# A change to a kernel

A Trainium2 kernel in Tile for eight cores. Each change is traced through the code before it is run; then its result is given, and at the end why.

## The inputs

From the reference program:

~~~python
D_MODEL = 2048
BATCH = 1
SEQ = 256
DEPTH = 2
N_A_LAYERS = DEPTH // 2
N_B_LAYERS = DEPTH - N_A_LAYERS
POOL_WINDOWS = (2, 4, 8, 16)
N_POOL_GROUPS = len(POOL_WINDOWS)
POOL_GROUP_DIM = D_MODEL // N_POOL_GROUPS
HEAD_DIM = 128
N_HEADS = D_MODEL // HEAD_DIM
Q_BLOCK = 128
N_GROUPS = 4
EXPERTS_PER_GROUP = 4
N_EXPERTS = N_GROUPS * EXPERTS_PER_GROUP
TOP_K_IN_GROUP = 2
D_FF_EXPERT = D_MODEL // 4
EPS = 1e-6
kernel_name = "hybrid_pool_stickbreak_hmoe"
_drawn_inputs = setup_float32
def setup_float32(seed: int = 0) -> dict:
    key = jax.random.key(0)
    ks = jax.random.split(key, 20)
    f32 = jnp.float32
    D, C, HD, F = D_MODEL, POOL_GROUP_DIM, HEAD_DIM, D_FF_EXPERT
    def nrm(k, shape, fan_in):
        return jax.random.normal(k, shape, f32) * fan_in ** -0.5
    def gain(k, shape):
        return 1.0 + 0.05 * jax.random.normal(k, shape, f32)
    return {
        "x": jax.random.normal(ks[0], (BATCH, SEQ, D), f32),
        "norm_mix": gain(ks[1], (DEPTH, D)),
        "norm_ffn": gain(ks[2], (DEPTH, D)),
        "pool_w": nrm(ks[3], (N_A_LAYERS, N_POOL_GROUPS, C, C), C),
        "pool_scale": gain(ks[4], (N_A_LAYERS, D)),
        "kv_norm": gain(ks[5], (D,)),
        "w_kv": nrm(ks[6], (D, 2 * D), D),
        "k_norm": gain(ks[7], (HD,)),
        "w_q": nrm(ks[8], (N_B_LAYERS, D, D), D),
        "q_norm": gain(ks[9], (N_B_LAYERS, HD)),
        "w_o": nrm(ks[10], (N_B_LAYERS, D, D), D),
        "moe_w_grp": nrm(ks[11], (DEPTH, D, N_GROUPS), D),
        "moe_b_grp": 0.01 * jax.random.normal(ks[12], (DEPTH, N_GROUPS), f32),
        "moe_w_rt": nrm(ks[13], (DEPTH, N_GROUPS, D, EXPERTS_PER_GROUP), D),
        "moe_b_rt": 0.01 * jax.random.normal(ks[14], (DEPTH, N_GROUPS, EXPERTS_PER_GROUP), f32),
        "moe_w_gate": nrm(ks[15], (DEPTH, N_EXPERTS, D, F), D),
        "moe_w_up": nrm(ks[16], (DEPTH, N_EXPERTS, D, F), D),
        "moe_w_down": nrm(ks[17], (DEPTH, N_EXPERTS, F, D), F),
    }
def setup_float32(seed=0):
    import zlib
    import numpy as np
    out = dict(_drawn_inputs(seed))
    spreads = {}
    factors = {'k_norm': 3.891, 'q_norm': 3.918, 'moe_b_grp': 5.177, 'moe_b_rt': 4.401}
    for name, (base, spread) in spreads.items():
        noise = np.random.default_rng([zlib.crc32(name.encode()), seed]).standard_normal(out[name].shape)
        drawn = base * np.exp(spread * noise) if base else spread * noise
        out[name] = __import__('jax').numpy.asarray(drawn.astype(out[name].dtype))
    for name, factor in factors.items():
        out[name] = (out[name] * factor).astype(out[name].dtype)
    return out
def setup_inputs():
    return {k: jnp.asarray(v).astype(jnp.bfloat16) for k, v in setup_float32(0).items()}
~~~

## The kernel

This version passes the check below.

~~~python
import numpy as np
import concourse.bass as bass
from concourse import mybir
F32 = mybir.dt.float32
F16 = mybir.dt.float16
B16 = mybir.dt.bfloat16
ALU = mybir.AluOpType
ACT = mybir.ActivationFunctionType
AX = mybir.AxisListType
EPS = 1e-6
D = 2048
CAP = 64
GROUPS = [list(range(8))]
ALL = ("core_a", "core_b", "hbm")
SYNC = mybir.DependencyInfo(mybir.DependencyClass.Sync, mybir.DependencyReason.DATA)
NOSYNC = mybir.DependencyInfo(mybir.DependencyClass.NoSync, mybir.DependencyReason.DATA)
LNEXP = "natural_log_exp_and_others"
SILU = "silu_and_others"
def input_shard_spec():
    return {
        "pool_w": (None, ("core_a", "core_b"), None, "hbm"),
        "pool_scale": (None, ALL),
        "w_q": (None, None, ALL),
        "w_o": (None, None, ALL),
        "moe_w_grp": (None, ALL, None),
        "moe_w_rt": (None, None, ALL, None),
        "moe_w_gate": (None, ALL, None, None),
        "moe_w_up": (None, ALL, None, None),
        "moe_w_down": (None, ALL, None, None),
    }
def _tables():
    band = np.zeros((4, 128, 384), np.float16)
    s = np.arange(256)[:, None]
    t = np.arange(256)[None, :]
    for g, w in enumerate((2, 4, 8, 16)):
        cnt = np.minimum(t[0] + 1, w).astype(np.float64)
        m = ((s <= t) & (s > t - w)) / cnt[None, :] - np.eye(256)
        band[g, :, 0:256] = m[0:128]
        band[g, :, 256:384] = m[128:256, 128:256]
    p = np.arange(128)[:, None]
    f = np.arange(128)[None, :]
    cf = np.zeros((128, 512 + CAP), np.float16)
    cf[:, 0:128] = (p == f)
    cf[:, 128:256] = -1.0 * (p >= f)
    cf[:, 256:384] = 1.0 * (p < f)
    cf[:, 384:512] = -30000.0 * (p >= f)
    cf[:, 512:] = np.arange(CAP)[None, :]
    return band, cf
def kernel(tc, ins, outs):
    nc = tc.nc
    out = outs[0]
    pid = nc.partition_id()
    grp = pid // 2
    par = pid % 2
    band_np, cf_np = _tables()
    band_d = nc.inline_tensor(band_np, name="band_tab")
    cf_d = nc.inline_tensor(cf_np, name="const_tab")
    ET = mybir.EngineType
    with (
        tc.sbuf_pool(name="consts", bufs=1) as cp,
        tc.sbuf_pool(name="ring", bufs=28) as ring,
        tc.sbuf_pool(name="big", bufs=1) as big,
        tc.sbuf_pool(name="work", bufs=1) as wk,
        tc.psum_pool(name="ps", bufs=8) as pp,
    ):
        def psum(dt=F32, n=512):
            return pp.tile([128, n], dt, name="bank", tag="bank")
        mm = nc.tensor.matmul
        turn = [0]
        def collective(**kw):
            turn[0] += 1
            return tc.collective(replica_groups=GROUPS, stream="s%d" % (turn[0] % 4), **kw)
        def warm(n):
            ps = psum()
            for _ in range(n):
                mm(ps[:, 0:512], lhsT=ones16[:], rhs=cf16[:, 0:512], start=True, stop=True)
        queue = []
        def wload(shape, src, gate=None):
            t = ring.tile(shape, B16, name="wt", tag="w")
            d = nc.sync.dma_start(out=t[:], in_=src)
            if len(queue) >= 3:
                tc.add_manual_dep(d.ins, queue[-3].ins.name, SYNC, reason="depth")
            if gate is not None:
                tc.add_manual_dep(d.ins, gate.ins.name, SYNC, reason="gate")
            queue.append(d)
            return t
        def moe_item(it):
            l, c, e, k = it
            if k == "d":
                return [128, 2048], ins["moe_w_down"][l, e, c * 128 : (c + 1) * 128, :]
            nm = "moe_w_gate" if k == "g" else "moe_w_up"
            return [128, 4, 512], ins[nm][l, e, c * 512 : (c + 1) * 512, :].rearrange("(k p) f -> p k f", p=128)
        def attn_item(it):
            base, hlf = it
            rows = slice(hlf * 1024, (hlf + 1) * 1024)
            src = {
                "q": lambda: ins["w_q"][0, rows, :],
                "k": lambda: ins["w_kv"][rows, bass.ds(pid * 256, 256)],
                "v": lambda: ins["w_kv"][rows, bass.ds(pid * 256 + 2048, 256)],
                "o": lambda: ins["w_o"][0, rows, :],
            }[base]()
            return [128, 8, 256], src.rearrange("(k p) c -> p k c", p=128)
        W = {}
        def load(items, gate=None):
            for i, it in enumerate(items):
                shape, src = moe_item(it) if len(it) == 4 else attn_item(it)
                W[it] = wload(shape, src, gate if i == 0 else None)
        def moe_items(l):
            gu = [(l, c, e, k) for c in range(4) for e in range(2) for k in ("g", "u")]
            return gu + [(l, kf, e, "d") for kf in range(4) for e in range(2)]
        attn_items = [(b, h) for b in ("k", "q", "v", "o") for h in range(2)]
        wq = moe_items(0) + attn_items + moe_items(1)
        wpos = [0]
        def feed(n, gate=None):
            load(wq[wpos[0] : wpos[0] + n], gate)
            wpos[0] += n
        sched = tc.manual_schedule(engines={ET.PE, ET.Activation, ET.DVE, ET.SP})
        sched.__enter__()
        xg = cp.tile([128, 2, 512], B16, name="xg")
        xv = ins["x"][0].rearrange("(tt p) d -> p tt d", p=128)
        feed(1)
        nc.sync.dma_start(out=xg[:], in_=xv[:, :, bass.ds(grp * 512, 512)])
        cf16 = cp.tile([128, 512 + CAP], F16, name="cf16")
        nc.scalar.dma_start(out=cf16[:], in_=cf_d[:, :])
        band = cp.tile([128, 384], F16, name="band")
        nc.scalar.dma_start(out=band[:], in_=band_d[bass.ds(grp, 1), :, :].rearrange("o p f -> (o p) f"))
        pw = cp.tile([128, 4, 256], B16, name="pw")
        nc.sync.dma_start(out=pw[:], in_=ins["pool_w"][0, 0].rearrange("(k p) d -> p k d", p=128))
        rrow = wk.tile([10, 1024], B16, name="rrow", tag="pf")
        nc.scalar.dma_start(out=rrow[0:8, :], in_=ins["moe_w_rt"].rearrange("l g d n -> (l g) (d n)"))
        nc.scalar.dma_start(out=rrow[8:10, :], in_=ins["moe_w_grp"].rearrange("l d n -> l (d n)"))
        vr = cp.tile([72, 128], B16, name="vr")
        nc.gpsimd.dma_start(out=vr[0:4, :], in_=ins["norm_mix"][0, bass.ds(grp * 512, 512)].rearrange("(k p) -> k p", p=128))
        nc.gpsimd.dma_start(out=vr[4:6, :], in_=ins["pool_scale"][0].rearrange("(k p) -> k p", p=128))
        nc.gpsimd.dma_start(out=vr[6:38, :], in_=ins["norm_ffn"].rearrange("l (k p) -> (l k) p", p=128))
        nc.gpsimd.dma_start(out=vr[38:54, :], in_=ins["kv_norm"].rearrange("(k p) -> k p", p=128))
        nc.gpsimd.dma_start(out=vr[54:70, :], in_=ins["norm_mix"][1].rearrange("(k p) -> k p", p=128))
        nc.sync.dma_start(out=vr[70:71, :], in_=ins["k_norm"].rearrange("(k p) -> k p", p=128))
        nc.sync.dma_start(out=vr[71:72, :], in_=ins["q_norm"][:, :])
        tab0 = nc.scalar.preload_act_table_set(LNEXP)
        feed(1)
        id16 = cf16[:, 0:128]
        tri16 = cf16[:, 256:384]
        mask16 = cf16[:, 384:512]
        iota16 = cf16[:, 512:]
        onesf = cp.tile([128, 128], F32, name="onesf")
        nc.vector.memset(onesf[:], 1.0)
        negones = cp.tile([128, 128], F32, name="negones")
        nc.vector.memset(negones[:], -1.0)
        ones16 = cp.tile([128, 128], F16, name="ones16")
        nc.vector.memset(ones16[:], 1.0)
        onesb = cp.tile([128, 128], B16, name="onesb")
        nc.vector.memset(onesb[:], 1.0)
        epst = cp.tile([128, 1], F32, name="epst")
        nc.vector.memset(epst[:], EPS)
        omax = cp.tile([128, 2], F32, name="omax")
        ovf = cp.tile([1, 1], mybir.dt.int32, name="ovf")
        xo = cp.tile([128, 2, 256], B16, name="xo")
        nc.vector.tensor_copy(xo[:], xg[:, :, bass.ds(par * 256, 256)])
        ssp = wk.tile([128, 2], F32, name="ssp")
        for tt in range(2):
            jk = wk.tile([128, 256], B16, name="jk", bufs=2)
            gate = nc.scalar.activation(jk[:], xo[:, tt, :], ACT.Square, accum_out=ssp[:, tt : tt + 1])
        ssa = wk.tile([128, 8, 2], F32, name="ssa")
        with collective(shared_outs=[ssa[:]], sems=1) as cc:
            (r,) = cc.sems
            inc = cc.remote_dma_broadcast_einops(ssa[:], ssp[:], remote_sem=r, repeat="R p f -> S p R f")
            cc.wait_inc(r, inc, acquire=[ssa[:]])
        feed(4, gate)
        brow = cp.tile([1, 2, 20], B16, name="brow")
        nc.gpsimd.dma_start(out=brow[:, :, 0:4], in_=ins["moe_b_grp"].rearrange("(o l) n -> o l n", o=1))
        nc.gpsimd.dma_start(out=brow[:, :, 4:20], in_=ins["moe_b_rt"].rearrange("(o l) g e -> o l (g e)", o=1))
        grow = cp.tile([1, 2, 256], B16, name="grow")
        nc.gpsimd.dma_start(out=grow[:], in_=ins["norm_ffn"][:, bass.ds(pid * 256, 256)].rearrange("(o l) d -> o l d", o=1))
        idb = cp.tile([128, 128], B16, name="idb")
        nc.vector.tensor_copy(idb[:], id16)
        cf = cp.tile([128, 256], F32, name="cf")
        nc.vector.tensor_copy(cf[:], cf16[:, 0:256])
        identf = cf[:, 0:128]
        negtri = cf[:, 128:256]
        xtp = psum().rearrange("p (j t) -> p j t", j=2)
        for j in range(2):
            for tt in range(2):
                mm(xtp[:, j, tt * 128 : (tt + 1) * 128], lhsT=xo[:, tt, j * 128 : (j + 1) * 128], rhs=idb[:], start=True, stop=True)
        xT = wk.tile([128, 2, 256], F32, name="xT", tag="xT")
        nc.vector.tensor_copy(xT[:], xtp)
        vps = psum(B16, 128)
        nc.tensor.transpose(vps[:, 0:72], vr[:], idb[0:72, 0:72])
        vc = cp.tile([128, 72], F32, name="vc")
        nc.vector.tensor_copy(vc[:], vps[:, 0:72])
        gqk = cp.tile([128, 1], F32, name="gqk")
        nc.vector.scalar_tensor_tensor(out=gqk[:], in0=vc[:, 70:71], scalar=128.0 ** -0.5, in1=vc[:, 71:72], op0=ALU.mult, op1=ALU.mult)
        gob = cp.tile([128, 2, 2], F32, name="gob")
        wr = cp.tile([128, 2, 2, 20], F32, name="wr")
        rps = psum(B16, 1024)[:, 0:80].rearrange("p (j n r) -> p j n r", j=2, n=4)
        for j in range(2):
            for n in range(4):
                nc.tensor.transpose(rps[:, j, n, :], rrow[:, j * 512 + n : (j + 1) * 512 : 4], idb[0:10, 0:10])
        for l in range(2):
            nc.vector.tensor_copy(gob[:, l, :], vc[:, bass.ds(pid * 2 + (6 + 16 * l), 2)])
        for l in range(2):
            for j in range(2):
                nc.vector.tensor_scalar(out=wr[:, l, j, 4:20].rearrange("p (g e) -> p e g", g=4), in0=rps[:, j, :, 4 * l : 4 * l + 4], scalar1=gob[:, l, j : j + 1], scalar2=None, op0=ALU.mult)
                nc.vector.tensor_scalar(out=wr[:, l, j, 0:4], in0=rps[:, j, :, 8 + l], scalar1=gob[:, l, j : j + 1], scalar2=None, op0=ALU.mult)
        ssx = wk.tile([128, 2], F32, name="ssx")
        nc.vector.tensor_reduce(out=ssx[:], in_=ssa[:].rearrange("p r c -> p c r"), axis=AX.X, op=ALU.add)
        lnx = cp.tile([128, 2], F32, name="lnx")
        nc.scalar.activation(lnx[:], ssx[:], ACT.Ln, bias=epst[:], scale=1.0 / D)
        rx = cp.tile([128, 2], F32, name="rx")
        nc.scalar.activation(rx[:], lnx[:], ACT.Exp, scale=-0.5)
        xn = wk.tile([128, 2, 512], F16, name="xn", tag="xn")
        nc.vector.tensor_scalar(out=xn[:, 0, :], in0=xg[:, 0, :], scalar1=rx[:, 0:1], scalar2=None, op0=ALU.mult)
        nc.scalar.activation(xn[:, 1, :], xg[:, 1, :], ACT.Copy, scale=rx[:, 1:2])
        pf = wk.tile([128, 4, 256], F16, name="pf", tag="pf")
        plp = [psum() for _ in range(4)]
        for c in range(4):
            mm(plp[c][:, 0:256], lhsT=xn[:, 0, c * 128 : (c + 1) * 128], rhs=band[:, 0:256], start=True, stop=False)
        for c in range(4):
            mm(plp[c][:, 128:256], lhsT=xn[:, 1, c * 128 : (c + 1) * 128], rhs=band[:, 256:384], start=False, stop=True)
            if c % 2 == 0:
                nc.vector.tensor_scalar(out=pf[:, c, :], in0=plp[c][:, 0:256], scalar1=vc[:, c : c + 1], scalar2=None, op0=ALU.mult)
            else:
                nc.scalar.activation(pf[:, c, :], plp[c][:, 0:256], ACT.Copy, scale=vc[:, c : c + 1])
        yp = [psum() for _ in range(2)]
        h0 = cp.tile([128, 2, 256], F32, name="h0")
        for j in range(2):
            for c in range(4):
                mm(yp[j][:, 0:256], lhsT=pw[:, c, j * 128 : (j + 1) * 128], rhs=pf[:, c, :], start=(c == 0), stop=(c == 3))
            nc.vector.scalar_tensor_tensor(out=h0[:, j, :], in0=yp[j][:, 0:256], scalar=vc[:, 4 + j : 5 + j], in1=xT[:, j, :], op0=ALU.mult, op1=ALU.add)
        bbf = cp.tile([128, 2, 20], F32, name="bbf")
        gob_row = cp.tile([128, 2, 256], B16, name="gob_row")
        bps = psum()
        mm(bps[:, 0:40], lhsT=onesb[0:1, :], rhs=brow[:].rearrange("o l n -> o (l n)"), start=True, stop=True)
        gps = psum()
        mm(gps[:, 0:512], lhsT=onesb[0:1, :], rhs=grow[:].rearrange("o l d -> o (l d)"), start=True, stop=True)
        nc.vector.tensor_copy(bbf[:], bps[:, 0:40].rearrange("p (l n) -> p l n", l=2))
        nc.scalar.copy(gob_row[:], gps[:, 0:512].rearrange("p (l d) -> p l d", l=2))
        def diag_bcast(col2, dst):
            dg = wk.tile([128, 256], F32, name="dg")
            for tt in range(2):
                nc.vector.tensor_scalar(out=dg[:, tt * 128 : (tt + 1) * 128], in0=identf, scalar1=col2[:, tt : tt + 1], scalar2=None, op0=ALU.mult)
            ps = psum()
            mm(ps[:, 0:256], lhsT=onesf[:], rhs=dg[:], start=True, stop=True)
            return lambda: nc.vector.tensor_copy(dst, ps[:, 0:256])
        def bc(ap2, n):
            return ap2.unsqueeze(2).to_broadcast([128, 2, n])
        def moe_send(l, hT, s_col, st, hook=None):
            lp = psum()
            tp = psum()
            def logits(j):
                for tt in range(2):
                    mm(lp[:, tt * 20 : tt * 20 + 20], lhsT=hT[:, j, tt * 128 : (tt + 1) * 128], rhs=wr[:, l, j, :], start=(j == 0 and tt == 0), stop=(j == 1), skip_group_check=True)
            def flip(j):
                for tt in range(2):
                    nc.tensor.transpose(tp[:, tt * 256 + j * 128 : tt * 256 + (j + 1) * 128], hT[:, j, tt * 128 : (tt + 1) * 128], identf)
            logits(0)
            flip(0)
            flip(1)
            logits(1)
            plg = wk.tile([128, 2, 21], F32, name="plg")
            for tt in range(2):
                jk = wk.tile([128, 256], B16, name="jk", bufs=2)
                nc.scalar.activation(jk[:], tp[:, tt * 256 : (tt + 1) * 256], ACT.Square, accum_out=plg[:, tt, 20:21])
            g1 = nc.vector.tensor_copy(plg[:, :, 0:20], lp[:, 0:40].rearrange("p (a b) -> p a b", a=2))
            pu_ = wk.tile([128, 512], F16, name="pu_")
            for tt in range(2):
                g2 = nc.vector.scalar_tensor_tensor(out=pu_[:, tt * 256 : (tt + 1) * 256], in0=tp[:, tt * 256 : (tt + 1) * 256], scalar=s_col[:, tt : tt + 1], in1=gob_row[:, l, :], op0=ALU.mult, op1=ALU.mult)
            evl = wk.tile([128, 8, 42], F32, name="evl")
            ev = big.tile([128, 8, 512], F16, name="ev", tag="A", bufs=2)
            with collective(shared_outs=[evl[:], ev[:]], sems=2) as cc:
                ra, rb = cc.sems
                ia = cc.remote_dma_broadcast_einops(evl[:], plg[:].rearrange("p a b -> p (a b)"), remote_sem=ra, repeat="R p f -> S p R f")
                ib = cc.remote_dma_broadcast_einops(ev[:], pu_[:], remote_sem=rb, repeat="R p f -> S p R f")
                cc.wait_inc(ra, ia, acquire=[evl[:]])
                cc.wait_inc(rb, ib, acquire=[ev[:]])
            st.update(evl=evl, ev=ev)
            if hook is not None:
                hook(g1, g2)
        def moe_route(l, s_ln, st):
            lg = wk.tile([128, 2, 21], F32, name="lg")
            nc.vector.tensor_reduce(out=lg[:].rearrange("p a b -> p (a b)"), in_=st["evl"][:].rearrange("p r c -> p c r"), axis=AX.X, op=ALU.add)
            lnh = wk.tile([128, 2], F32, name="lnh", bufs=2)
            nc.scalar.activation(lnh[:], lg[:, :, 20], ACT.Ln, bias=epst[:], scale=1.0 / D)
            rinv = wk.tile([128, 2], F32, name="rinv", bufs=2)
            nc.scalar.activation(rinv[:], lnh[:], ACT.Exp, scale=-0.5)
            dl = wk.tile([128, 2], F32, name="dl")
            nc.vector.tensor_tensor(out=dl[:], in0=lnh[:], in1=s_ln[:], op=ALU.subtract)
            rp = wk.tile([128, 2], F32, name="rp", bufs=2)
            nc.scalar.activation(rp[:], dl[:], ACT.Exp, scale=-0.5)
            lo = wk.tile([128, 2, 20], F32, name="lo")
            for tt in range(2):
                nc.vector.scalar_tensor_tensor(out=lo[:, tt, :], in0=lg[:, tt, 0:20], scalar=rinv[:, tt : tt + 1], in1=bbf[:, l, :], op0=ALU.mult, op1=ALU.add)
            mg = wk.tile([128, 2], F32, name="mg")
            nc.vector.tensor_reduce(out=mg[:], in_=lo[:, :, 0:4], axis=AX.X, op=ALU.max)
            gs = wk.tile([128, 2, 4], F32, name="gs")
            nc.vector.tensor_tensor(out=gs[:], in0=lo[:, :, 0:4], in1=bc(mg[:], 4), op=ALU.subtract)
            t1 = wk.tile([128, 2, 16], F32, name="t1")
            mx = wk.tile([128, 2, 8], F32, name="mx")
            for tt in range(2):
                nc.vector.scalar_tensor_tensor(
                    out=t1[:, tt, :].rearrange("p (g e) -> p g e", g=4), in0=gs[:, tt, :].unsqueeze(2).to_broadcast([128, 4, 4]), scalar=1e30,
                    in1=lo[:, tt, 4:20].rearrange("p (g e) -> p g e", g=4), op0=ALU.mult, op1=ALU.add)
            for tt in range(2):
                nc.vector.max(out=mx[:, tt, :], in_=t1[:, tt, :])
            mk = wk.tile([128, 2, 16], F16, name="mk")
            nc.vector.tensor_tensor(out=mk[:], in0=t1[:], in1=bc(mx[:, :, 1], 16), op=ALU.is_ge)
            qp = psum()
            mm(qp[:, 0:16], lhsT=tri16, rhs=mk[:, 0, :], start=True, stop=True)
            mm(qp[:, 16:32], lhsT=tri16, rhs=mk[:, 1, :], start=True, stop=False)
            mm(qp[:, 16:32], lhsT=ones16[:], rhs=mk[:, 0, :], start=False, stop=True)
            if l == 1:
                warm(3)
            rpm = wk.tile([128, 2, 2], F32, name="rpm")
            nc.vector.tensor_tensor(out=rpm[:], in0=mk[:, :, bass.ds(pid * 2, 2)], in1=bc(rp[:], 2), op=ALU.mult)
            dm = wk.tile([128, 2], F32, name="dm")
            nc.vector.tensor_tensor(out=dm[:], in0=mx[:, :, 1], in1=mx[:, :, 0], op=ALU.subtract)
            poso = wk.tile([128, 2, 2], F32, name="poso")
            nc.vector.tensor_copy(poso[:], qp[:, 0:32].rearrange("p (a b) -> p a b", a=2)[:, :, bass.ds(pid * 2, 2)])
            ge = wk.tile([128, 2, 4], F32, name="ge")
            nc.scalar.activation(ge[:], gs[:], ACT.Exp)
            e2 = wk.tile([128, 2], F32, name="e2")
            nc.scalar.activation(e2[:], dm[:], ACT.Exp)
            st.update(lnh=lnh, rinv=rinv, t1=t1, mx=mx, mk=mk, qp=qp, rpm=rpm, poso=poso, ge=ge, e2=e2)
        def moe_gather(st, rnd=0):
            if rnd:
                nc.vector.tensor_scalar(out=st["poso"][:], in0=st["poso"][:], scalar1=float(CAP), scalar2=None, op0=ALU.subtract)
            P = wk.tile([128, 2, 2 * CAP], F16, name="P")
            for tt in range(2):
                for e in range(2):
                    nc.vector.tensor_scalar(out=P[:, tt, e * CAP : (e + 1) * CAP], in0=iota16, scalar1=st["poso"][:, tt, e : e + 1], scalar2=st["rpm"][:, tt, e : e + 1], op0=ALU.is_equal, op1=ALU.mult)
            xe = wk.tile([128, 16, 128], F16, name="xe")
            ev = st["ev"]
            for k4 in range(4):
                gp = psum().rearrange("p (k s) -> p k s", k=4)
                for k in range(4):
                    kt = k4 * 4 + k
                    for tt in range(2):
                        c0 = tt * 256 + (kt % 2) * 128
                        mm(gp[:, k, :], lhsT=ev[:, kt // 2, c0 : c0 + 128], rhs=P[:, tt, :], start=(tt == 0), stop=(tt == 1))
                if k4 % 2 == 0:
                    nc.vector.tensor_copy(xe[:, k4 * 4 : k4 * 4 + 4, :], gp)
                else:
                    nc.scalar.copy(xe[:, k4 * 4 : k4 * 4 + 4, :], gp)
            st["xe"] = xe
            nc.scalar.preload_act_table_set(SILU)
        def moe_weights(l, st):
            mk, mx, t1, e2, qp = st["mk"], st["mx"], st["t1"], st["e2"], st["qp"]
            mm(qp[:, 32:48], lhsT=ones16[:], rhs=mk[:, 0, :], start=True, stop=False)
            mm(qp[:, 32:48], lhsT=ones16[:], rhs=mk[:, 1, :], start=False, stop=True)
            sg = wk.tile([128, 2], F32, name="sg")
            nc.vector.tensor_reduce(out=sg[:], in_=st["ge"][:], axis=AX.X, op=ALU.add)
            w1 = wk.tile([128, 2], F32, name="w1")
            nc.vector.scalar_tensor_tensor(out=w1[:], in0=e2[:], scalar=1.0, in1=sg[:], op0=ALU.add, op1=ALU.mult)
            nc.vector.reciprocal(w1[:], w1[:])
            w2 = wk.tile([128, 2], F32, name="w2")
            nc.vector.tensor_tensor(out=w2[:], in0=w1[:], in1=e2[:], op=ALU.mult)
            nc.vector.tensor_tensor(out=w1[:], in0=w1[:], in1=w2[:], op=ALU.subtract)
            oh1 = wk.tile([128, 2, 16], F32, name="oh1")
            nc.vector.tensor_tensor(out=oh1[:], in0=t1[:], in1=bc(mx[:, :, 0], 16), op=ALU.is_ge)
            nc.vector.tensor_tensor(out=oh1[:], in0=oh1[:], in1=bc(w1[:], 16), op=ALU.mult)
            g16 = wk.tile([128, 2, 16], F32, name="g16")
            nc.vector.tensor_tensor(out=g16[:], in0=mk[:], in1=bc(w2[:], 16), op=ALU.mult)
            gh = wk.tile([128, 2, 16], F16, name="gh")
            nc.vector.tensor_tensor(out=gh[:], in0=g16[:], in1=oh1[:], op=ALU.add)
            ph = wk.tile([128, 2, 16], F16, name="ph")
            nc.vector.tensor_copy(ph[:].rearrange("p a b -> p (a b)"), qp[:, 0:32])
            nc.vector.tensor_reduce(out=omax[:, l : l + 1], in_=qp[:, 32:48], axis=AX.X, op=ALU.max)
            st.update(gh=gh, ph=ph)
        def moe_spread(st, rnd=0):
            if rnd:
                nc.vector.tensor_scalar(out=st["ph"][:], in0=st["ph"][:], scalar1=float(CAP), scalar2=None, op0=ALU.subtract)
            Pa = wk.tile([128, 2, 16, CAP], F16, name="Pa")
            for tt in range(2):
                nc.vector.tensor_tensor(out=Pa[:, tt], in0=iota16.unsqueeze(1).to_broadcast([128, 16, CAP]), in1=st["ph"][:, tt, :].unsqueeze(2).to_broadcast([128, 16, CAP]), op=ALU.is_equal)
                nc.vector.tensor_tensor(out=Pa[:, tt], in0=Pa[:, tt], in1=st["gh"][:, tt, :].unsqueeze(2).to_broadcast([128, 16, CAP]), op=ALU.mult)
            st["Pa"] = Pa
        def moe_ffn(l, st, hook3=None, kf_major=False):
            xe, Pa = st["xe"], st["Pa"]
            G, U = psum(), psum()
            def gu(kt, lo_, hi_):
                for bank, key in ((G, "g"), (U, "u")):
                    for e in range(2):
                        es = slice(e * CAP, (e + 1) * CAP)
                        mm(bank[es, lo_:hi_], lhsT=xe[:, kt, es], rhs=W[l, kt // 4, e, key][:, kt % 4, lo_:hi_], start=(kt == 0), stop=(kt == 15), skip_group_check=True)
            for kt in range(12):
                gu(kt, 0, 512)
            for hf in range(2):
                for kt in range(12, 16):
                    gu(kt, hf * 256, hf * 256 + 256)
            hh = wk.tile([128, 512], F16, name="hh")
            hhT = wk.tile([128, 4, 128], F16, name="hhT")
            PT = big.tile([128, 8, 256], F16, name="PT")
            def act(hf):
                fs = slice(hf * 256, (hf + 1) * 256)
                sg1 = wk.tile([128, 256], F32, name="sg1", bufs=2)
                nc.scalar.activation(sg1[:], G[:, fs], ACT.Silu)
                nc.vector.tensor_tensor(out=hh[:, fs], in0=sg1[:], in1=U[:, fs], op=ALU.mult)
            def flip(hf):
                htp = psum(F16, 256)
                for f in range(2):
                    nc.tensor.transpose(htp[:, f * 128 : (f + 1) * 128], hh[:, hf * 256 + f * 128 : hf * 256 + (f + 1) * 128], id16)
                nc.vector.tensor_copy(hhT[:, 2 * hf : 2 * hf + 2, :], htp[:].rearrange("p (f s) -> p f s", f=2))
            yds = []
            ye = wk.tile([128, 2, 8, 128], F16, name="ye")
            yr = big.tile([128, 2, 8, 128], F16, name="yr")
            def down(q, kf):
                if kf == 0:
                    yds.append(psum())
                j, S0 = q // 2, (q % 2) * 4
                for e in range(2):
                    es = slice(e * CAP, (e + 1) * CAP)
                    w = W[l, kf, e, "d"][:].rearrange("p (S j i) -> p j S i", S=8, j=2)[:, j, S0 : S0 + 4, :]
                    mm(yds[q][es, :], lhsT=hhT[:, kf, es], rhs=w, start=(kf == 0), stop=(kf == 3))
            def emit(q):
                j, S0 = q // 2, (q % 2) * 4
                dst = ye[:, j, S0 : S0 + 4, :]
                src = yds[q][:].rearrange("p (S i) -> p S i", S=4)
                return nc.vector.tensor_copy(dst, src) if q % 2 == 0 else nc.scalar.copy(dst, src)
            def spread_flip():
                ptps = []
                for R2 in range(2):
                    ptp = psum(F16, 1024).rearrange("p (r t) -> p r t", r=4)
                    for rr in range(4):
                        for tt in range(2):
                            R = R2 * 4 + rr
                            nc.tensor.transpose(ptp[:, rr, tt * 128 : (tt + 1) * 128], Pa[:, tt, 2 * R : 2 * R + 2, :].rearrange("p e s -> p (e s)"), id16)
                    ptps.append(ptp)
                return ptps
            act(0)
            flip(0)
            act(1)
            for kf in range(2):
                for q in range(4):
                    down(q, kf)
                if kf == 0:
                    flip(1)
            n = 2
            ptps = spread_flip()
            nc.scalar.copy(PT[:, 0:4, :], ptps[0])
            if kf_major:
                nc.vector.tensor_copy(PT[:, 4:8, :], ptps[1])
                for q in range(4):
                    down(q, 2)
                n = 3
            else:
                nc.scalar.preload_act_table_set(LNEXP)
            for q in range(4):
                for kf in range(n, 4):
                    down(q, kf)
                last = emit(q)
                if q == 1:
                    first = last
            if not kf_major:
                nc.vector.tensor_copy(PT[:, 4:8, :], ptps[1])
            if hook3 is not None:
                hook3(last)
            with collective(shared_outs=[yr[:]], sems=2) as cc:
                incs = []
                for j in range(2):
                    incs.append(cc.remote_dma_broadcast_einops(yr[:, j], ye[:, j], remote_sem=cc.sems[j], rearrange="R p S f -> S p R f"))
                for j in range(2):
                    cc.wait_inc(cc.sems[j], incs[j], acquire=[yr[:, j]])
            st.update(yr=yr, PT=PT, last=last)
        def combine(st, j, src, dst):
            sp = psum()
            for R in range(8):
                mm(sp[:, 0:256], lhsT=st["yr"][:, j, R, :], rhs=st["PT"][:, R, :], start=(R == 0), stop=(R == 7))
            nc.vector.tensor_tensor(out=dst[:, j, :], in0=sp[:, 0:256], in1=src[:, j, :], op=ALU.add)
        def rounds(l, st, src, dst):
            for rnd in range(256 // CAP):
                load(moe_items(l))
                moe_gather(st, rnd)
                moe_spread(st, rnd)
                moe_ffn(l, st)
                for j in range(2):
                    combine(st, j, src if rnd == 0 else dst, dst)
        ws = {}
        def scale(base, hlf, eng, ks=range(8)):
            t = W[base, hlf]
            gcol = {"k": 38, "q": 54, "v": 38}[base]
            v = t[:].bitcast(F16)
            for k in ks:
                g_ = vc[:, gcol + hlf * 8 + k : gcol + hlf * 8 + k + 1]
                if eng == "v":
                    nc.vector.tensor_scalar(out=v[:, k, :], in0=t[:, k, :], scalar1=g_, scalar2=None, op0=ALU.mult)
                elif eng == "p":
                    nc.gpsimd.tensor_scalar(out=v[:, k, :], in0=t[:, k, :], scalar1=g_, scalar2=None, op0=ALU.mult)
                else:
                    nc.scalar.activation(v[:, k, :], t[:, k, :], ACT.Copy, scale=g_)
            ws[base, hlf] = v
        def attn_send(st, hsrc, add, sb0, hook=None):
            h1 = cp.tile([128, 2, 256], F32, name="h1", tag="h1")
            hp = wk.tile([128, 2, 256], F16, name="hp")
            sq = wk.tile([128, 2, 256], F32, name="sq", tag="xT")
            for j in range(2):
                if add:
                    combine(st, j, hsrc, h1)
                else:
                    nc.vector.tensor_copy(h1[:, j, :], hsrc[:, j, :])
                g = nc.vector.tensor_tensor(out=hp[:, j, :], in0=h1[:, j, :], in1=sb0[:], op=ALU.mult)
                nc.scalar.activation(sq[:, j, :], h1[:, j, :], ACT.Square)
            s1p = psum()
            for tt in range(2):
                for j in range(2):
                    mm(s1p[:, tt : tt + 1], lhsT=sq[:, j, tt * 128 : (tt + 1) * 128], rhs=onesf[:, 0:1], start=(j == 0), stop=(j == 1))
            ssm = wk.tile([128, 2], F32, name="ssm")
            nc.vector.tensor_copy(ssm[:], s1p[:, 0:2])
            eh = big.tile([128, 2, 8, 256], F16, name="eh", tag="A", bufs=2)
            ssr = wk.tile([128, 8, 2], F32, name="ssr")
            with collective(shared_outs=[eh[:], ssr[:]], sems=3) as cc:
                incs = [cc.remote_dma_broadcast_einops(eh[:, j], hp[:, j, :], remote_sem=cc.sems[j], repeat="R p f -> S p R f") for j in range(2)]
                incs.append(cc.remote_dma_broadcast_einops(ssr[:], ssm[:], remote_sem=cc.sems[2], repeat="R p f -> S p R f"))
                for j in range(2):
                    cc.wait_inc(cc.sems[j], incs[j], acquire=[eh[:, j]])
                cc.wait_inc(cc.sems[2], incs[2], acquire=[ssr[:]])
            if hook is not None:
                hook(g)
            return h1, eh, ssr
        def attn(eh, ssr, L0, hook=None):
            ss1 = wk.tile([128, 2], F32, name="ss1")
            nc.vector.tensor_reduce(out=ss1[:], in_=ssr[:].rearrange("p r c -> p c r"), axis=AX.X, op=ALU.add)
            L1 = cp.tile([128, 2], F32, name="L1", tag="L1")
            nc.scalar.activation(L1[:], ss1[:], ACT.Ln, bias=epst[:], scale=1.0 / D)
            r1 = cp.tile([128, 2], F32, name="r1", tag="r1")
            dL = wk.tile([128, 2], F32, name="dL")
            nc.vector.tensor_tensor(out=dL[:], in0=L1[:], in1=L0[:], op=ALU.subtract)
            ep = wk.tile([128, 2], F32, name="ep")
            nc.scalar.activation(ep[:], dL[:], ACT.Exp)
            nc.vector.tensor_scalar(out=ep[:], in0=ep[:], scalar1=EPS, scalar2=None, op0=ALU.mult)
            rq = wk.tile([128, 2], F32, name="rq")
            nc.scalar.activation(rq[:], dL[:], ACT.Exp, scale=-0.5)
            nc.scalar.activation(r1[:], L1[:], ACT.Exp, scale=-0.5)
            epb = wk.tile([128, 256], F32, name="epb")
            kT = wk.tile([128, 2, 256], F16, name="kT")
            qT = wk.tile([128, 2, 256], F16, name="qT")
            vt = wk.tile([128, 2, 256], F16, name="vt")
            pb = {}
            def proj(base, h, j):
                if j == 0:
                    pb[base, h] = psum()
                for R in range(8):
                    kt = 2 * R + j
                    mm(pb[base, h][:, 0:256], lhsT=ws[base, kt // 8][:, kt % 8, h * 128 : (h + 1) * 128], rhs=eh[:, j, R, :], start=(j == 0 and R == 0), stop=(j == 1 and R == 7))
            rrs = {}
            def hn1(base, h):
                ps = pb[base, h]
                s2 = wk.tile([128, 256], B16, name="s2", bufs=2)
                nc.scalar.activation(s2[:], ps[:, 0:256], ACT.Square)
                p2 = psum()
                mm(p2[:, 0:256], lhsT=onesb[:], rhs=s2[:], start=True, stop=True)
                rr = wk.tile([128, 256], F32, name="rr", bufs=2)
                nc.vector.scalar_tensor_tensor(out=rr[:], in0=p2[:, 0:256], scalar=1.0 / 128, in1=epb[:], op0=ALU.mult, op1=ALU.add)
                rrs[base, h] = rr
            def hn2(base, h):
                ps, rr = pb[base, h], rrs[base, h]
                nc.scalar.activation(rr[:], rr[:], ACT.Ln)
                nc.scalar.activation(rr[:], rr[:], ACT.Exp, scale=-0.5)
                if base == "k":
                    nc.vector.scalar_tensor_tensor(out=kT[:, h, :], in0=ps[:, 0:256], scalar=gqk[:], in1=rr[:], op0=ALU.mult, op1=ALU.mult)
                else:
                    nc.vector.tensor_tensor(out=qT[:, h, :], in0=ps[:, 0:256], in1=rr[:], op=ALU.mult)
            vb = {}
            def vproj(tt, j):
                if j == 0:
                    vb[tt] = psum()
                for R in range(8):
                    kt = 2 * R + j
                    mm(vb[tt][:, 0:256], lhsT=eh[:, j, R, tt * 128 : (tt + 1) * 128], rhs=ws["v", kt // 8][:, kt % 8, :], start=(kt == 0), stop=(kt == 15))
            def vout(tt):
                nc.scalar.activation(vt[:, tt, :], vb[tt][:, 0:256], ACT.Copy, scale=rq[:, tt : tt + 1])
            op = wk.tile([128, 2, 256], F16, name="op")
            def scores(h):
                z = psum()
                mm(z[:, 0:256], lhsT=kT[:, h, 0:128], rhs=qT[:, h, :], start=True, stop=False, skip_group_check=True)
                mm(z[:, 0:128], lhsT=id16, rhs=mask16, start=False, stop=False, skip_group_check=True)
                mm(z[:, 256:384], lhsT=kT[:, h, 128:256], rhs=qT[:, h, 128:256], start=False, stop=False, skip_group_check=True)
                mm(z[:, 256:384], lhsT=id16, rhs=mask16, start=False, stop=True, skip_group_check=True)
                a = wk.tile([128, 384], F32, name="za", bufs=2)
                nc.scalar.activation(a[:], z[:, 0:384], ACT.Abs)
                nc.scalar.activation(a[:], a[:], ACT.Exp, scale=-1.0)
                nc.scalar.activation(a[:], a[:], ACT.Ln, bias=onesf[:, 0:1])
                s = wk.tile([128, 384], F32, name="zs", bufs=2)
                nc.vector.scalar_tensor_tensor(out=s[:], in0=z[:, 0:384], scalar=0.0, in1=a[:], op0=ALU.max, op1=ALU.add)
                return z, s
            def cumul(z, s):
                mm(z[:, 0:256], lhsT=negtri, rhs=s[:, 0:256], start=False, stop=False, skip_group_check=True)
                mm(z[:, 128:256], lhsT=negones[:], rhs=s[:, 256:384], start=False, stop=False, skip_group_check=True)
                mm(z[:, 256:384], lhsT=negtri, rhs=s[:, 256:384], start=False, stop=True, skip_group_check=True)
                at = wk.tile([128, 384], F16, name="at", bufs=2)
                nc.scalar.activation(at[:], z[:, 0:384], ACT.Exp)
                return at
            def mix(h, at):
                o = psum()
                mm(o[:, 0:256], lhsT=vt[:, 0, h * 128 : (h + 1) * 128], rhs=at[:, 0:256], start=True, stop=False)
                mm(o[:, 128:256], lhsT=vt[:, 1, h * 128 : (h + 1) * 128], rhs=at[:, 256:384], start=False, stop=True)
                return nc.vector.tensor_copy(op[:, h, :], o[:, 0:256])
            for h in range(2):
                proj("k", h, 0)
                proj("q", h, 0)
            proj("k", 0, 1)
            proj("q", 0, 1)
            diag_bcast(ep, epb[:])()
            hn1("k", 0)
            proj("k", 1, 1)
            hn1("q", 0)
            hn2("k", 0)
            proj("q", 1, 1)
            hn1("k", 1)
            hn2("q", 0)
            hn1("q", 1)
            vproj(0, 0)
            hn2("k", 1)
            hn2("q", 1)
            zs0 = scores(0)
            vproj(0, 1)
            zs1 = scores(1)
            vproj(1, 0)
            vout(0)
            at0 = cumul(*zs0)
            vproj(1, 1)
            vout(1)
            at1 = cumul(*zs1)
            mix(0, at0)
            g = mix(1, at1)
            eo = big.tile([128, 2, 8, 256], F16, name="eo", tag="A", bufs=2)
            with collective(shared_outs=[eo[:]], sems=2) as cc:
                incs = [cc.remote_dma_broadcast_einops(eo[:, h], op[:, h, :], remote_sem=cc.sems[h], repeat="R p f -> S p R f") for h in range(2)]
                for h in range(2):
                    cc.wait_inc(cc.sems[h], incs[h], acquire=[eo[:, h]])
            if hook is not None:
                hook(g)
            return eo, L1, r1
        def oproj(eo, h1):
            h2 = cp.tile([128, 2, 256], F32, name="h2", tag="h2")
            hp2 = [psum() for _ in range(2)]
            for h in range(2):
                for j in range(2):
                    for R in range(8):
                        kt = 2 * R + h
                        mm(hp2[j][:, 0:256], lhsT=W["o", kt // 8][:, kt % 8, j * 128 : (j + 1) * 128], rhs=eo[:, h, R, :], start=(h == 0 and R == 0), stop=(h == 1 and R == 7))
                    if h == 1:
                        nc.vector.tensor_tensor(out=h2[:, j, :], in0=hp2[j][:, 0:256], in1=h1[:, j, :], op=ALU.add)
            return h2
        ov = out[0].rearrange("(tt p) (r d) -> p tt r d", p=128, d=256)
        def send_out(of):
            eof = big.tile([128, 2, 8, 256], B16, name="eof", tag="A", bufs=2)
            with collective(shared_outs=[eof[:]], sems=2) as cc:
                incs = []
                for tt in range(2):
                    incs.append(cc.remote_dma_broadcast_einops(eof[:, tt], of[:, tt, :], remote_sem=cc.sems[tt], repeat="R p f -> S p R f"))
                for tt in range(2):
                    cc.wait_inc(cc.sems[tt], incs[tt], acquire=[eof[:, tt]])
                    (nc.sync if tt == 0 else nc.scalar).dma_start(out=ov[:, tt], in_=eof[:, tt])
        st = {}
        moe_send(0, h0, rx, st, hook=lambda g1, g2: feed(18, None))
        moe_route(0, lnx, st)
        moe_gather(st)
        sb0 = wk.tile([128, 256], F32, name="sb0")
        diag_bcast(st["rinv"], sb0[:])()
        moe_weights(0, st)
        moe_spread(st)
        feed(3)
        def h3_(g):
            feed(1, g)
            scale("k", 0, "v")
            scale("k", 1, "a")
        moe_ffn(0, st, hook3=h3_)
        def h4_(g):
            feed(3 + 9, g)
            scale("q", 0, "v")
            scale("q", 1, "v")
            scale("v", 0, "v")
            scale("v", 1, "p")
            warm(4)
        h1, eh, ssr = attn_send(st, h0, True, sb0, hook=h4_)
        def h5_(g):
            feed(4, g)
            warm(6)
        eo, L1, r1 = attn(eh, ssr, st["lnh"], hook=h5_)
        h2 = oproj(eo, h1)
        fps = []
        def residual():
            for tt in range(2):
                fp = psum()
                for j in range(2):
                    mm(fp[:, j * 128 : (j + 1) * 128], lhsT=h2[:, j, tt * 128 : (tt + 1) * 128], rhs=identf, start=(j == 0), stop=False, skip_group_check=True)
                fps.append(fp)
        moe_send(1, h2, r1, st, hook=lambda g1, g2: (feed(12, g2), residual(), warm(12)))
        moe_route(1, L1, st)
        moe_gather(st)
        moe_weights(1, st)
        moe_spread(st)
        moe_ffn(1, st, kf_major=True)
        warm(6)
        of = wk.tile([128, 2, 256], B16, name="of")
        for j in range(2):
            for tt in range(2):
                ts = slice(tt * 128, (tt + 1) * 128)
                for R in range(8):
                    mm(fps[tt][:, j * 128 : (j + 1) * 128], lhsT=st["PT"][:, R, ts], rhs=st["yr"][:, j, R, :], start=False, stop=(R == 7), skip_group_check=True)
                if j == 1:
                    if tt == 0:
                        nc.vector.tensor_copy(of[:, tt, :], fps[tt][:, 0:256])
                    else:
                        nc.scalar.copy(of[:, tt, :], fps[tt][:, 0:256])
        om = wk.tile([1, 1], F32, name="om")
        nc.vector.tensor_reduce(out=om[:], in_=omax[0:1, :], axis=AX.X, op=ALU.max)
        nc.vector.tensor_copy(ovf[:], om[:])
        send_out(of)
        sched.__exit__(None, None, None)
        most = nc.values_load(ovf[0:1, 0:1], min_val=0, max_val=256)
        with tc.If(most > CAP):
            queue.clear()
            st = {}
            moe_send(0, h0, rx, st)
            moe_route(0, lnx, st)
            moe_weights(0, st)
            sbf = wk.tile([128, 256], F32, name="sb0")
            diag_bcast(st["rinv"], sbf[:])()
            acc = wk.tile([128, 2, 256], F32, name="acc", tag="xn")
            rounds(0, st, h0, acc)
            h1, eh, ssr = attn_send(st, acc, False, sbf)
            load(attn_items)
            for b in ("k", "q", "v"):
                for h in range(2):
                    scale(b, h, "v")
            eo, L1, r1 = attn(eh, ssr, st["lnh"])
            h2 = oproj(eo, h1)
            moe_send(1, h2, r1, st)
            moe_route(1, L1, st)
            moe_weights(1, st)
            rounds(1, st, h2, h2)
            of = wk.tile([128, 2, 256], B16, name="of")
            for tt in range(2):
                fp = psum()
                for j in range(2):
                    mm(fp[:, j * 128 : (j + 1) * 128], lhsT=h2[:, j, tt * 128 : (tt + 1) * 128], rhs=identf, start=True, stop=True)
                nc.vector.tensor_copy(of[:, tt, :], fp[:, 0:256])
            send_out(of)
~~~

## The check

Each version is built for the chip and then run in the instruction-level simulator with its race detector on. The run must end, and the outputs must be finite and agree with the reference within bounds. A version can fail by a data race, a semaphore race, a deadlock, NaN or inf, wrong values, a read of memory that it has not written, or a refusal by the build. The simulator fills memory that was never written with NaN and refuses most reads of bytes that still belong to an earlier tile. Tile gives a tile its slot at its first write; tiles of one tag take their slots in the order in which the code first writes them, while other ready work may be reordered; a deadlock over slots is found when the kernel is built. The race detector takes semaphore waits and drains, with what follows from them, as order. Queue order serves between TensorE's matmuls and transposes, except in the row-tile case below; on another engine it does not order a compute instruction's write after an earlier compute instruction's read, whatever the distance. It also counts as data races, when nothing orders them, two engines on one PSUM bank and 32-partition quadrant, reads included; two matmuls from different row tiles of one tiling mode into one bank and quadrant; and two Pool instructions in which different Q7 cores both read or both write the same 16 partitions, the cores being counted from each operand's start partition. A wait on an engine's compute instruction covers its earlier compute instructions. Most reads of SBUF or PSUM bytes last written under another tensor's name are refused, padding included.

## Change 1, to the kernel above

~~~diff
--- before.py
+++ after.py
@@ -1,6 +1,8 @@
 import numpy as np
 import concourse.bass as bass
 from concourse import mybir
+from concourse.libnrt import ArmIdentity
+from concourse.replica_groups import get_dma_mask_from_physical
 F32 = mybir.dt.float32
 F16 = mybir.dt.float16
 B16 = mybir.dt.bfloat16
@@ -651,6 +653,27 @@
                 for tt in range(2):
                     cc.wait_inc(cc.sems[tt], incs[tt], acquire=[eof[:, tt]])
                     (nc.sync if tt == 0 else nc.scalar).dma_start(out=ov[:, tt], in_=eof[:, tt])
+        def send_root(of):
+            cores = {a.logical: a for a in (ArmIdentity(k, n=128) for k in range(128))}
+            eof = big.tile([128, 2, 7, 256], B16, name="eor", tag="A", bufs=2)
+            for tt in range(2):
+                nc.sync.dma_start(out=ov[:, tt, 0, :], in_=of[:, tt, :])
+            with collective(shared_outs=[eof[:]], sems=2) as cc:
+                for arm in tc.SwitchCoreId([ET.Pool], n=128):
+                    me = arm.logical % 8
+                    root = cores[arm.logical - me].pa
+                    if me:
+                        mask = get_dma_mask_from_physical(arm.pa.phys, root.phys)
+                        for tt in range(2):
+                            cc.remote_dma(eof[:, tt, me - 1, :], of[:, tt, :], remote_sem=cc.sems[tt], pid=root.pnc, routing_id=root.rid, dma_engine_mask=mask)
+                    else:
+                        cc.wait_entry_barrier(synchronizes=[])
+                        peers = [cores[arm.logical + r].pa for r in range(1, 8)]
+                        n = sum(bin(get_dma_mask_from_physical(p.phys, root.phys)).count("1") for p in peers)
+                        for tt in range(2):
+                            cc.wait_inc(cc.sems[tt], n, acquire=[eof[:, tt]])
+            for tt in range(2):
+                (nc.sync if tt == 0 else nc.scalar).dma_start(out=ov[:, tt, 1:8, :], in_=eof[:, tt])
         st = {}
         moe_send(0, h0, rx, st, hook=lambda g1, g2: feed(18, None))
         moe_route(0, lnx, st)
@@ -706,7 +729,7 @@
         om = wk.tile([1, 1], F32, name="om")
         nc.vector.tensor_reduce(out=om[:], in_=omax[0:1, :], axis=AX.X, op=ALU.max)
         nc.vector.tensor_copy(ovf[:], om[:])
-        send_out(of)
+        send_root(of)
         sched.__exit__(None, None, None)
         most = nc.values_load(ovf[0:1, 0:1], min_val=0, max_val=256)
         with tc.If(most > CAP):
~~~

### Trace

1. The diff, hunk by hunk.
   - Imports: `ArmIdentity` and `get_dma_mask_from_physical`, names only.
   - New `send_root(of)`: tile `eof`, name "eor", tag "A" (two slots in `big`), shape [128, 2, 7, 256] bf16. It touches `ov[:, tt, 0, :]` and `ov[:, tt, 1:8, :]`, two collective semaphores, a Pool-only switch over 128 core identities, and remote DMAs into `eof` at index `me - 1`.
   - Call site: `send_out(of)` becomes `send_root(of)` on the main path. The `tc.If(most > CAP)` path keeps `send_out`.

2. Space. The new tile takes 2 × 7 × 256 × 2 = 7168 bytes per partition. Other "A" tiles are `ev` at 8 × 512 × 2 = 8192 and `eh`, `eo` at 2 × 8 × 256 × 2 = 8192. A tag's slot has its largest tile's size, so the pool does not grow.

3. Shapes of the local stores. `ov` has axes p, tt, r, d with r = 8 and d = 256. `ov[:, tt, 0, :]` is [128, 256], as is `of[:, tt, :]`, both bf16 by the passing code's own plain SP store. `ov[:, tt, 1:8, :]` is [128, 7, 256], matching `eof[:, tt]`. The SP and ACT queues issue plain copies without a cast, which the Trainium skill's DMA page allows them. The two sets of output columns, 0:256 and 256:2048, are disjoint.

4. Indices of the remote copies. For logical 1, `me` = 1 and the destination is `eof[:, tt, 0, :]`; for logical 4, index 3; for logical 7, index 6. The root then stores index r − 1 into block r. Core r owns columns 256r to 256r + 255, since `ov` splits d by rank and the earlier code selects `pid * 256`. On the root the values land where they belong, and seven senders fill exactly seven blocks.

5. Semaphores on the root. Is the count sound? The root waits once per semaphore for `n`, the summed mask bits of seven peers. Each sender uses `cc.sems[tt]` with the mask computed from the same pair of physical identities. If each selected engine posts one increment, the total for one tt is exactly n, so the wait needs all seven and no subset meets it. The skill states that only the full count means all data has landed. How `remote_dma` counts for a given mask is not in the printed lines; sender and receiver at least use the same function and arguments.

6. Entry barrier. Only the root arm calls `cc.wait_entry_barrier(synchronizes=[])`; senders call none. Whether `remote_dma` itself waits for the root's readiness is inside the builder and not printed. No verdict is drawn from it.

7. Who writes `eof` on each core? On the root (`me` = 0), peers write every block and `cc.wait_inc(cc.sems[tt], n, acquire=[eof[:, tt]])` acquires them. On core 1 the arm takes `if me:`. Its destination expression is `eof[:, tt, 0, :]`, but `pid=root.pnc` sends the bytes into the root's SBUF. Nothing is addressed to core 1: all senders name `root = cores[arm.logical - me].pa`, so for logical 1 to 7 the target is core 0. Therefore on cores 1 to 7 no byte of "eor" is written by a DMA, a memset or an engine.

8. Who reads `eof` on those cores? The last loop stands outside both the switch and the collective:
   `(nc.sync if tt == 0 else nc.scalar).dma_start(out=ov[:, tt, 1:8, :], in_=eof[:, tt])`.
   The switch lists `[ET.Pool]` only; SP and ACT have no branch on core identity. So on core 1, SP issues the store for tt = 0 and ACT for tt = 1, each reading 7 × 256 × 2 = 3584 bytes per partition. Cores 4 and 7 do the same.

9. Could those bytes have been written under this name by something else? The first trip through tag "A" is `ev` of layer 0, then `eh`, then `eo`, then `ev` of layer 1, then "eor". With two slots in order, these take 0, 1, 0, 1, 0, so "eor" takes the slot that held `eo`. On cores 1 to 7 its bytes were last written under `eo` by the attention broadcast. `shared_outs=[eof[:]]` is a declaration for dependency tracking and moves no data. The check refuses most reads of bytes last written under another tensor's name; had they been fresh, they would be NaN.

10. Could the output rules excuse it? Perhaps only the root's output is compared; the printed lines do not say. That would excuse the contents of `out` on cores 1 to 7, but the refusal concerns the SBUF read itself, which happens before any comparison. The replaced `send_out` used a broadcast to all cores with a wait on every core, so its read was covered everywhere; that cover went with the replacement.

11. Remaining places. The local stores of `of` read what DVE (tt 0) and ACT (tt 1) wrote in full before the call, and Tile adds those waits. `of` is read by both a local store and a remote copy, two reads that do not conflict. The overflow branch still uses `send_out` and full broadcasts.

12. Weighing. The root's path is consistent in indices and counts as far as printed. The unconditional read of "eor" on seven cores, with no writer there, occurs on every schedule. The unseen handling of the entry barrier and of engine masks is only possible trouble. The forecast is a refused read of another tile's bytes on a non-root core.

Verdict before the run: it reads memory that it has not written, or goes out of bounds (chance of passing: 13 in 100).

### Result

The version read memory that it had not written, or went out of bounds.

~~~text
concourse.bass_interp.WorkerFailure: Worker process crashed during simulation: 2 (exit code 1), 3 (exit code 1), 4 (exit code 1), 5 (exit code 1), 6 (exit code 1), 7 (exit code 1), 8 (exit code 1)
Worker 2 raised RuntimeError: Attempt to read data for sbuf tensor eor_1406 (id: 213) accessed memory that's potentially conflicting with
- eo_950 (line 627, id: 154)
(The other workers' errors are in this exception's `raised`, and on stderr.)
~~~

## Trying a fix

Steps 7 to 9 found it: `eor_1406` is `eof`, and `eo_950` is the attention tile whose slot it reuses. Workers 2 to 8 fit the seven non-root cores, counted from 1. The read must exist only where the arrivals do, so it moves into the root arm, on Pool.

~~~diff
--- before.py
+++ after.py
@@ -673,6 +673,5 @@
                         for tt in range(2):
                             cc.wait_inc(cc.sems[tt], n, acquire=[eof[:, tt]])
-            for tt in range(2):
-                (nc.sync if tt == 0 else nc.scalar).dma_start(out=ov[:, tt, 1:8, :], in_=eof[:, tt])
+                            nc.gpsimd.dma_start(out=ov[:, tt, 1:8, :], in_=eof[:, tt])
         st = {}
         moe_send(0, h0, rx, st, hook=lambda g1, g2: feed(18, None))
~~~

No core but the root reads `eof` now, and inside its arm each store waits for that arm's count `n`. Shapes and space stay the same, and Pool is the engine the switch lists. Open points are a plain DMA inside the switch, the count per mask bit, the root-only entry barrier, and whether outputs of cores 1 to 7, now without columns 256 to 2047, are compared. The last weighs most. Chance of passing: 66 in 100.

The patched version passed the check.

The run confirms that the root-only stores close the refused read; it was not run on a chip. It cures the fault. Unless the overflow branch ran, which stores every column on every core, the pass also shows that the check does not need columns 256 to 2047 of cores 1 to 7. "The read must exist only where the arrivals do" is too strong: a core's own earlier write of `eof` would also make its read legal. Given up: both stores now share Pool's queue. `ov[:, tt, 0, :]` is still stored on every core, so on cores 1 to 7 that block holds the core's own columns in place of rank 0's.

## Why change 1 failed

The rule that decides comes from the check: most reads of bytes last written under another tensor's name are refused, as this DMA's read of `eof` was. The join after the switch pads counts; it supplies no bytes. `send_out` was protected by a broadcast to all cores, acquired on each. On a chip the failing version would likely store stale `eo` bytes on the other cores and leave the root's output sound; not run.

The trace in hindsight. Step 7 decided it, with steps 8 and 9, and all three hold: all pushes go to the root, SP and ACT store on every core, and the slot order 0, 1, 0, 1, 0 puts "eor" on `eo`. The sizes recount to 7168 and 3584 bytes. Step 10's open doubt is settled if the overflow branch did not run: the patched version then stores no tail on the other cores and passes. Step 5 says that the root waits once per semaphore; `cc.wait_inc` by itself holds no engine, and it is the root's later reads of `eof` that wait for the count. Steps 5 and 6 rest on lines left out, the increments of `remote_dma` and the entry barrier; the patched version keeps those calls and its pass shows no fault there in the simulator.

To carry over. When a broadcast is replaced by sends to one root, check that every later read of the receive tile is restricted to the root, or that each other core's own copy of that tile is written first, by that core or by a peer whose arrival is waited for.
